# Filler matmuls on the tensor engine at its waiting points, from the prologue through the mixer, dense FFN and router

A Trainium2 kernel in raw Bass, reviewed for correctness before it was run.

## The reference

~~~python
import jax, jax.numpy as jnp
from jax import lax
import numpy as np
D_MODEL = 1024
BATCH = 1
SEQ = 128
DEPTH = 2
DEC_BATCH = 1
DEC_SEQ = 128
PAST_LEN = 128
GRID_W = 64
N_BRANCH = 4
BR_W = D_MODEL // N_BRANCH
MLA_HEADS = 4
MLA_NOPE = 64
MLA_ROPE = 32
MLA_QK = MLA_NOPE + MLA_ROPE
MLA_V = BR_W // MLA_HEADS
MLA_Q_LORA = 256
MLA_KV_LORA = 128
SC_W = BR_W
SC_K = 3
NA_HEADS = 4
NA_HD = BR_W // NA_HEADS
NA_W = NA_HEADS * NA_HD
NA_WIN_R = 8
NA_WIN_C = 16
CF_W = BR_W
CF_K = 31
D_FF = 3584
N_EXPERTS = 8
TOP_K = 2
D_FF_E = 3584
N_DENSE = (DEPTH + 1) // 2
N_MOE = DEPTH // 2
ROPE_THETA = 10000.0
EPS = 1e-6
Q_BLOCK = 128
DENSE_SWEEP_KEYS = 2048
_S1 = MLA_Q_LORA
_S2 = _S1 + MLA_KV_LORA + MLA_ROPE
_S3 = _S2 + 3 * SC_W
_S4 = _S3 + 3 * NA_W
_S5 = _S4 + 2 * CF_W
IN_COLS = _S5 + N_BRANCH * D_MODEL
IN_SPLITS = (_S1, _S2, _S3, _S4, _S5)
kernel_name = 'hybrid_diffusion_mla_natten_conv_step'
def rmsnorm(x, g):
    xf = x.astype(jnp.float32)
    y = xf * lax.rsqrt(jnp.mean(xf * xf, axis=-1, keepdims=True) + EPS)
    return (y * g.astype(jnp.float32)).astype(x.dtype)
def layernorm(x, g, b):
    xf = x.astype(jnp.float32)
    mu = jnp.mean(xf, axis=-1, keepdims=True)
    var = jnp.mean(jnp.square(xf - mu), axis=-1, keepdims=True)
    y = (xf - mu) * lax.rsqrt(var + EPS)
    return (y * g.astype(jnp.float32) + b.astype(jnp.float32)).astype(x.dtype)
def dwconv(x, w):
    K = w.shape[0]
    return lax.conv_general_dilated(x, w[:, None, :].astype(x.dtype), window_strides=(1,),
                                    padding=[(K // 2, K // 2)], dimension_numbers=('NWC', 'WIO', 'NWC'),
                                    feature_group_count=x.shape[-1])
def axial_rope(x):
    S = x.shape[1]
    half = MLA_ROPE // 2
    nf = half // 2
    t = jnp.arange(S)
    inv = ROPE_THETA ** (-jnp.arange(nf, dtype=jnp.float32) / nf)
    def rot(xa, pos):
        ang = pos.astype(jnp.float32)[:, None] * inv[None, :]
        cos = jnp.cos(ang)[None, :, None, :].astype(x.dtype)
        sin = jnp.sin(ang)[None, :, None, :].astype(x.dtype)
        x1, x2 = xa[..., :nf], xa[..., nf:]
        return jnp.concatenate([x1 * cos - x2 * sin, x1 * sin + x2 * cos], axis=-1)
    return jnp.concatenate([rot(x[..., :half], t // GRID_W), rot(x[..., half:], t % GRID_W)], axis=-1)
def rope_tail(x):
    return jnp.concatenate([x[..., :MLA_NOPE], axial_rope(x[..., MLA_NOPE:])], axis=-1)
def _attn(q, k, v, scale):
    s = jnp.einsum('bqhd,bkhd->bhqk', q, k, preferred_element_type=jnp.float32) * scale
    p = jax.nn.softmax(s, axis=-1).astype(v.dtype)
    return jnp.einsum('bhqk,bkhd->bqhd', p, v)
def dense_attention(q, k, v, scale):
    Bn, Sq, H, dq = q.shape
    if k.shape[1] < DENSE_SWEEP_KEYS or Sq % Q_BLOCK:
        return _attn(q, k, v, scale)
    qb = jnp.moveaxis(q.reshape(Bn, Sq // Q_BLOCK, Q_BLOCK, H, dq), 1, 0)
    ob = lax.map(lambda qi: _attn(qi, k, v, scale), qb)
    return jnp.moveaxis(ob, 0, 1).reshape(Bn, Sq, H, v.shape[-1])
def mla_keys_values(ckv, kpe, w_ukv, g_k):
    Bn, L, _ = ckv.shape
    kv = (ckv @ w_ukv).reshape(Bn, L, MLA_HEADS, MLA_NOPE + MLA_V)
    k_pe = jnp.broadcast_to(kpe[:, :, None, :], (Bn, L, MLA_HEADS, MLA_ROPE))
    k = rmsnorm(jnp.concatenate([kv[..., :MLA_NOPE], k_pe], axis=-1), g_k)
    return k, kv[..., MLA_NOPE:]
def neighbourhood_attention(q, k, v, k_ctx, v_ctx, rpb):
    Bn, S, H, dh = q.shape
    R = S // GRID_W
    wr = min(NA_WIN_R, R)
    scale = dh ** -0.5
    qg = q.reshape(Bn, R, GRID_W, H, dh)
    kg = k.reshape(Bn, R, GRID_W, H, dh)
    vg = v.reshape(Bn, R, GRID_W, H, dh)
    rows = jnp.arange(R)
    row_idx = jnp.clip(rows - wr // 2, 0, R - wr)[:, None] + jnp.arange(wr)[None, :]
    k_rows = kg[:, row_idx]
    v_rows = vg[:, row_idx]
    cols = jnp.arange(GRID_W)
    col_start = jnp.clip(cols - NA_WIN_C // 2, 0, GRID_W - NA_WIN_C)
    col_ok = (cols[None, :] >= col_start[:, None]) & (cols[None, :] < col_start[:, None] + NA_WIN_C)
    dr = row_idx - rows[:, None]
    dc = jnp.clip(cols[None, :] - cols[:, None], -(NA_WIN_C - 1), NA_WIN_C - 1)
    bias = rpb[:, dr[:, None, :, None] + (NA_WIN_R - 1), dc[None, :, None, :] + (NA_WIN_C - 1)]
    s_loc = jnp.einsum('brchd,brikhd->bhrcik', qg, k_rows, preferred_element_type=jnp.float32) * scale
    s_loc = jnp.where(col_ok[:, None, :], s_loc + bias[None].astype(jnp.float32), -jnp.inf)
    s_ctx = jnp.einsum('brchd,blhd->bhrcl', qg, k_ctx, preferred_element_type=jnp.float32) * scale
    n_loc = wr * GRID_W
    s = jnp.concatenate([s_loc.reshape(Bn, H, R, GRID_W, n_loc), s_ctx], axis=-1)
    p = jax.nn.softmax(s, axis=-1).astype(v.dtype)
    p_loc = p[..., :n_loc].reshape(Bn, H, R, GRID_W, wr, GRID_W)
    o = (jnp.einsum('bhrcik,brikhd->brchd', p_loc, v_rows)
         + jnp.einsum('bhrcl,blhd->brchd', p[..., n_loc:], v_ctx))
    return o.reshape(Bn, S, H * dh)
def swiglu(h, w_g, w_u, w_d):
    return (jax.nn.silu(h @ w_g) * (h @ w_u)) @ w_d
def moe_swiglu(h, w_router, w_g, w_u, w_d):
    shp = h.shape
    t = h.reshape(-1, D_MODEL)
    logits = (t @ w_router).astype(jnp.float32)
    top_v, top_i = lax.top_k(logits, TOP_K)
    top_w = jax.nn.softmax(top_v, axis=-1)
    gate = jnp.sum(jax.nn.one_hot(top_i, N_EXPERTS, dtype=jnp.float32) * top_w[..., None], axis=1).astype(h.dtype)
    out = jnp.zeros_like(t)
    for e in range(N_EXPERTS):
        out = out + gate[:, e:e + 1] * swiglu(t, w_g[e], w_u[e], w_d[e])
    return out.reshape(shp)
def trunk_layer(x, cvec, l, P, ctx):
    latent = ctx is not None
    Bn, S, _ = x.shape
    mod = (jax.nn.silu(cvec) @ P['w_ada'][l] + P['b_ada'][l]).reshape(cvec.shape[0], 1, 6, D_MODEL)
    shift1, scale1, gate1, shift2, scale2, gate2 = (mod[:, :, i] for i in range(6))
    h = rmsnorm(x, P['g_norm1'][l]) * (1 + scale1) + shift1
    p_qa, p_kva, p_sc, p_na, p_cf, p_gate = jnp.split(h @ P['w_in'][l], IN_SPLITS, axis=-1)
    q = rmsnorm(p_qa, P['g_qa'][l]) @ P['w_uq'][l]
    q = rmsnorm(q.reshape(Bn, S, MLA_HEADS, MLA_QK), P['g_mla_q'][l])
    ckv = rmsnorm(p_kva[..., :MLA_KV_LORA], P['g_kva'][l])
    kpe = p_kva[..., MLA_KV_LORA:]
    k, v = mla_keys_values(ckv, kpe, P['w_ukv'][l], P['g_mla_k'][l])
    if latent:
        q = rope_tail(q)
        k = rope_tail(k)
        k_c, v_c = mla_keys_values(ctx[0], ctx[1], P['w_ukv'][l], P['g_mla_k'][l])
        k = jnp.concatenate([k_c, k], axis=1)
        v = jnp.concatenate([v_c, v], axis=1)
    o_a = dense_attention(q, k, v, MLA_QK ** -0.5).reshape(Bn, S, MLA_HEADS * MLA_V)
    b_g, c_g, xv = jnp.split(p_sc, 3, axis=-1)
    o_b = b_g * dwconv(c_g * xv, P['sc_w'][l])
    q_na, k_na, v_na = (z.reshape(Bn, S, NA_HEADS, NA_HD) for z in jnp.split(p_na, 3, axis=-1))
    q_na = rmsnorm(q_na, P['g_na_q'][l])
    k_na = rmsnorm(k_na, P['g_na_k'][l])
    if latent:
        o_c = neighbourhood_attention(q_na, k_na, v_na, ctx[2], ctx[3], P['na_rpb'][l])
    else:
        o_c = dense_attention(q_na, k_na, v_na, NA_HD ** -0.5).reshape(Bn, S, NA_W)
    a_cf, b_cf = jnp.split(p_cf, 2, axis=-1)
    u = dwconv(a_cf * jax.nn.sigmoid(b_cf), P['cf_w'][l]) + P['cf_b'][l]
    o_d = jax.nn.silu(layernorm(u, P['cf_ln_g'][l], P['cf_ln_b'][l]))
    branches = jnp.stack([o_a, o_b, o_c, o_d], axis=2)
    proj = jnp.einsum('bsnc,ncd->bsnd', branches, P['w_br'][l])
    gates = jax.nn.sigmoid(p_gate.reshape(Bn, S, N_BRANCH, D_MODEL))
    x = x + gate1 * (jnp.sum(gates * proj, axis=2) @ P['w_o'][l])
    h2 = rmsnorm(x, P['g_norm2'][l]) * (1 + scale2) + shift2
    if l % 2 == 0:
        j = l // 2
        f = swiglu(h2, P['w_ff_gate'][j], P['w_ff_up'][j], P['w_ff_down'][j])
    else:
        j = l // 2
        f = moe_swiglu(h2, P['w_router'][j], P['w_e_gate'][j], P['w_e_up'][j], P['w_e_down'][j])
    x = x + gate2 * f
    if latent:
        return x, None
    return x, (ckv, kpe, k_na, v_na)
def setup_inputs(seed: int = 0) -> dict:
    key = jax.random.key(seed)
    ks = iter(jax.random.split(key, 48))
    def nrm(shape, scale=1.0):
        return jax.random.normal(next(ks), shape, jnp.float32) * scale
    def gain(shape):
        return 1.0 + nrm(shape, 0.02)
    D = D_MODEL
    return {
        'x_prompt': nrm((BATCH, SEQ, D)),
        'x_sample': nrm((DEC_BATCH, DEC_SEQ, D)),
        'cache_mla_ckv': nrm((DEC_BATCH, DEPTH, PAST_LEN, MLA_KV_LORA)),
        'cache_mla_kpe': nrm((DEC_BATCH, DEPTH, PAST_LEN, MLA_ROPE)),
        'cache_na_k': nrm((DEC_BATCH, DEPTH, PAST_LEN, NA_HEADS, NA_HD)),
        'cache_na_v': nrm((DEC_BATCH, DEPTH, PAST_LEN, NA_HEADS, NA_HD)),
        'c': nrm((DEC_BATCH, D)),
        'c_ctx': nrm((D,)),
        'w_ada': nrm((DEPTH, D, 6 * D), D ** -0.5),
        'b_ada': nrm((DEPTH, 6 * D), 0.01),
        'g_norm1': gain((DEPTH, D)),
        'w_in': nrm((DEPTH, D, IN_COLS), D ** -0.5),
        'g_qa': gain((DEPTH, MLA_Q_LORA)),
        'w_uq': nrm((DEPTH, MLA_Q_LORA, MLA_HEADS * MLA_QK), MLA_Q_LORA ** -0.5),
        'g_kva': gain((DEPTH, MLA_KV_LORA)),
        'w_ukv': nrm((DEPTH, MLA_KV_LORA, MLA_HEADS * (MLA_NOPE + MLA_V)), MLA_KV_LORA ** -0.5),
        'g_mla_q': gain((DEPTH, MLA_QK)),
        'g_mla_k': gain((DEPTH, MLA_QK)),
        'sc_w': nrm((DEPTH, SC_K, SC_W), SC_K ** -0.5),
        'g_na_q': gain((DEPTH, NA_HD)),
        'g_na_k': gain((DEPTH, NA_HD)),
        'na_rpb': nrm((DEPTH, NA_HEADS, 2 * NA_WIN_R - 1, 2 * NA_WIN_C - 1), 0.1),
        'cf_w': nrm((DEPTH, CF_K, CF_W), CF_K ** -0.5),
        'cf_b': nrm((DEPTH, CF_W), 0.01),
        'cf_ln_g': gain((DEPTH, CF_W)),
        'cf_ln_b': nrm((DEPTH, CF_W), 0.01),
        'w_br': nrm((DEPTH, N_BRANCH, BR_W, D), BR_W ** -0.5),
        'w_o': nrm((DEPTH, D, D), D ** -0.5),
        'g_norm2': gain((DEPTH, D)),
        'w_ff_gate': nrm((N_DENSE, D, D_FF), D ** -0.5),
        'w_ff_up': nrm((N_DENSE, D, D_FF), D ** -0.5),
        'w_ff_down': nrm((N_DENSE, D_FF, D), D_FF ** -0.5),
        'w_router': nrm((N_MOE, D, N_EXPERTS), D ** -0.5),
        'w_e_gate': nrm((N_MOE, N_EXPERTS, D, D_FF_E), D ** -0.5),
        'w_e_up': nrm((N_MOE, N_EXPERTS, D, D_FF_E), D ** -0.5),
        'w_e_down': nrm((N_MOE, N_EXPERTS, D_FF_E, D), D_FF_E ** -0.5),
    }
def reference(x_prompt, x_sample, cache_mla_ckv, cache_mla_kpe, cache_na_k, cache_na_v, c, c_ctx,
              w_ada, b_ada, g_norm1, w_in, g_qa, w_uq, g_kva, w_ukv, g_mla_q, g_mla_k, sc_w,
              g_na_q, g_na_k, na_rpb, cf_w, cf_b, cf_ln_g, cf_ln_b, w_br, w_o, g_norm2,
              w_ff_gate, w_ff_up, w_ff_down, w_router, w_e_gate, w_e_up, w_e_down):
    P = dict(w_ada=w_ada, b_ada=b_ada, g_norm1=g_norm1, w_in=w_in, g_qa=g_qa, w_uq=w_uq, g_kva=g_kva,
             w_ukv=w_ukv, g_mla_q=g_mla_q, g_mla_k=g_mla_k, sc_w=sc_w, g_na_q=g_na_q, g_na_k=g_na_k,
             na_rpb=na_rpb, cf_w=cf_w, cf_b=cf_b, cf_ln_g=cf_ln_g, cf_ln_b=cf_ln_b, w_br=w_br, w_o=w_o,
             g_norm2=g_norm2, w_ff_gate=w_ff_gate, w_ff_up=w_ff_up, w_ff_down=w_ff_down,
             w_router=w_router, w_e_gate=w_e_gate, w_e_up=w_e_up, w_e_down=w_e_down)
    y_prompt = x_prompt
    cvec_ctx = c_ctx[None, :]
    ckv_l, kpe_l, nak_l, nav_l = [], [], [], []
    for l in range(DEPTH):
        y_prompt, st = trunk_layer(y_prompt, cvec_ctx, l, P, None)
        ckv_l.append(st[0])
        kpe_l.append(st[1])
        nak_l.append(st[2])
        nav_l.append(st[3])
    new_mla_ckv = jnp.stack(ckv_l, axis=1)
    new_mla_kpe = jnp.stack(kpe_l, axis=1)
    new_na_k = jnp.stack(nak_l, axis=1)
    new_na_v = jnp.stack(nav_l, axis=1)
    y_sample = x_sample
    for l in range(DEPTH):
        y_sample, _ = trunk_layer(y_sample, c, l, P,
                                  (cache_mla_ckv[:, l], cache_mla_kpe[:, l], cache_na_k[:, l], cache_na_v[:, l]))
    return (y_prompt, y_sample, new_mla_ckv, new_mla_kpe, new_na_k, new_na_v)
_drawn_inputs = setup_inputs
def setup_inputs(seed=0):
    import zlib
    import numpy as np
    out = dict(_drawn_inputs(seed))
    spreads = {}
    factors = {'g_qa': 8.0,
     'g_kva': 2.867,
     'g_mla_q': 4.3,
     'g_mla_k': 8.0,
     'g_na_q': 8.0,
     'g_na_k': 2.995,
     'na_rpb': 4.227,
     'cf_b': 5.4,
     'cf_ln_g': 2.781,
     'cf_ln_b': 5.595}
    for name, (base, spread) in spreads.items():
        noise = np.random.default_rng([zlib.crc32(name.encode()), seed]).standard_normal(out[name].shape)
        drawn = base * np.exp(spread * noise) if base else spread * noise
        out[name] = __import__('jax').numpy.asarray(drawn.astype(out[name].dtype))
    for name, factor in factors.items():
        out[name] = (out[name] * factor).astype(out[name].dtype)
    return out
~~~

## The kernel before

This version passed the check below.

Parts that the change does not touch are left out, as marked.

~~~python
import concourse.bass as bass
from concourse import mybir
from contextlib import ExitStack
F32 = mybir.dt.float32
F32R = mybir.dt.float32r
I32 = mybir.dt.int32
ALU = mybir.AluOpType
ACT = mybir.ActivationFunctionType
AX = mybir.AxisListType
P = 128
D = 1024
KT = D // P
TOK = 128
NT = 2 * TOK
DEPTH = 2
GRID_W = 64
HEADS = 4
QL, KVL, ROPE, NOPE = 256, 128, 32, 64
QK = NOPE + ROPE
HD = 64
BW = 256
CFK, SCK = 31, 3
DFF = 3584
CHUNKS = DFF // 512
NEXP = 8
STRIP = 32
ITEM_STRIPS = (4, 1, 3, 3, 3, 1, 3, 2)
ITEM_RANK = (0, 7, 1, 2, 3, 6, 4, 5)
FIXED = NEXP - 1
OVER_STRIPS = 2
OVER_CAP = STRIP * OVER_STRIPS
LEVELS = 3
TURNED_STRIPS = 3
OVER = 512 // (STRIP * OVER_STRIPS + 1)
ITEMS = NEXP + OVER
VIRT = NEXP * (1 + LEVELS)
THREES = sum(1 for _n in ITEM_STRIPS[:FIXED] if _n == 3)
OTHERS = FIXED - THREES
# ... lines 39 to 42 left out
RES_BANKS = (4, 5, 7, 6, 1, 3, 5, 7)
# ... lines 44 to 47 left out
EPS = 1e-6
RAW = 3
HALF = 2048
PIECE = HALF // 2
PIECES = 4
C_QA, C_SC, C_NA, C_CF, C_GATE = 0, 416, 1184, 1952, 2464
V_N1, V_N2, V_QA, V_CFB, V_LNG, V_LNB, V_SC, V_CF = 0, 8, 16, 18, 20, 22, 24, 30
V_ROWS = V_CF + 2 * CFK
K_ID, K_UP, K_IOTA, K_MASK, K_FLIP = 0, 128, 256, 384, 512
K_COS, K_SIN = 640, 656
K_KEPT = 672
K_EXP = K_KEPT
K_LEFT, K_KEY, K_RANK, K_NUM = (K_EXP + VIRT + 8 * _n for _n in range(4))
K_COLS = K_NUM + OVER
M_TOK, M_SC, M_CF, M_GATE, M_BR, M_O, M_HALVES = 0, 5, 8, 10, 26, 30, 34
# ... lines 63 to 70 left out
FFN = ffn_order()
FFN_HALVES = 2 * len(FFN)
E_SLOTS = 9
LOOP_SLOTS = 7
PAIRS = CHUNKS // 2
STEPS = 2 * PAIRS + 1
E_LOADS = [(_kind, _q) for _q in range(2) for _kind in ("up", "gate")]
# ... lines 78 to 80 left out
LOADS = len(E_LOADS)
# ... lines 82 to 87 left out
B_GATE, B_UP, B_TURN, B_Y, B_SIDE, B_LAST = 0, 1, 2, 3, 5, 7
B_LATE, B_LATE_UP = B_SIDE, B_SIDE + 1
UP_PARTS = (B_GATE, B_UP, B_LATE)
Y_PARTS = (B_Y, B_Y + 1, B_LAST)
SCATTER_BANKS = (B_Y, B_Y + 1, B_Y, B_Y + 1)
SCATTER_LAST = (B_TURN, B_GATE, B_Y, B_Y + 1)
E_SELECT = 2
MIXER = [("tok", 0, 2), ("na_qk", 0, 2), ("na_v", 0, 1), ("sc", 0, 2), ("sc", 1, 1), ("cf", 0, 2)] \
    + [("gates", c, 2) for c in range(8)] + [("branch", c, 2) for c in range(2)] + [("out", c, 2) for c in range(2)]
ADA_LEAD = (0, 2, 1, 3)
ADA_FIRST = len(ADA_LEAD)
ADA_MIX = {6: 4, 22: 5, 24: 6, 26: 7, 28: 8, 30: 9}
ADA_FF = {0: [(0, 10), (0, 11)]}
# ... lines 101 to 104 left out
ADA_BANK = (7, 4, 5, 6, 7, 7, 4, 7, 4, 7, 4, 5) \
# ... lines 106 to 127 left out
SLOTS = plan_slots()
SLOT_OF = []
FIRST_HALF = []
ROLE = []
ADA_SLOT = []
ADA_UNIT = []
MIX, FF = [[], []], []
# ... lines 135 to 144 left out
HALVES = len(SLOT_OF)
# ... lines 146 to 155 left out
def build(nc, x_prompt, x_sample, cache_mla_ckv, cache_mla_kpe, cache_na_k, cache_na_v, c, c_ctx,
# ... lines 157 to 160 left out
    with ExitStack() as ctx:
        def sb(name, shape, dt=F32):
            return ctx.enter_context(nc.sbuf_tensor(name, shape, dt))
        def sem(name):
            return ctx.enter_context(nc.semaphore(name))
# ... lines 166 to 168 left out
        QT = sb("QT", [P, 2, HEADS, TOK])
        KTt = sb("KTt", [P, 3, HEADS, TOK])
        consts = sb("consts", [P, K_KEPT])
        ones = sb("ones", [P, P])
        vecT = sb("vecT", [P, DEPTH, V_ROWS])
# ... lines 174 to 178 left out
        with ExitStack() as dense:
            whi = dense.enter_context(nc.sbuf_tensor("whi", [P, PIECES, PIECE], F32R))
            wlo = dense.enter_context(nc.sbuf_tensor("wlo", [P, PIECES, PIECE], F32R))
            acts_hi = dense.enter_context(nc.sbuf_tensor("acts_hi", [P, 2 * HALF], F32R))
            acts_lo = dense.enter_context(nc.sbuf_tensor("acts_lo", [P, 2 * HALF], F32R))
            xT = dense.enter_context(nc.sbuf_tensor("xT", [P, KT, NT], F32))
            KV = dense.enter_context(nc.sbuf_tensor("KV", [P, 3, 512], F32))
            tokN = dense.enter_context(nc.sbuf_tensor("tokN", [P, 2, 768], F32))
            tokA = dense.enter_context(nc.sbuf_tensor("tokA", [P, 2, 416], F32))
            bias = dense.enter_context(nc.sbuf_tensor("bias", [P, HEADS, TOK], F32))
            wuq = dense.enter_context(nc.sbuf_tensor("wuq", [P, 2, 384], F32))
            wukv = dense.enter_context(nc.sbuf_tensor("wukv", [P, 512], F32))
            scpad = dense.enter_context(nc.sbuf_tensor("scpad", [P, 2, 2, TOK + 2], F32))
            cfpad = dense.enter_context(nc.sbuf_tensor("cfpad", [P, 2, 2, TOK + 30], F32))
            conv = dense.enter_context(nc.sbuf_tensor("conv", [P, 2, NT], F32))
            cond32 = dense.enter_context(nc.sbuf_tensor("cond32", [P, KT, 32], F32))
            vrow = dense.enter_context(nc.sbuf_tensor("vrow", [P, P], F32))
            badaT = dense.enter_context(nc.sbuf_tensor("badaT", [P, DEPTH, 48], F32))
            gkv_b = dense.enter_context(nc.sbuf_tensor("gkv_b", [P, KVL], F32))
            gq_b = dense.enter_context(nc.sbuf_tensor("gq_b", [P, QK], F32))
            gk_b = dense.enter_context(nc.sbuf_tensor("gk_b", [P, QK], F32))
            gnq_b = dense.enter_context(nc.sbuf_tensor("gnq_b", [P, HD], F32))
            gnk_b = dense.enter_context(nc.sbuf_tensor("gnk_b", [P, HD], F32))
        e_raw = sb("e_raw", [P, E_SLOTS - RAW, 2 * HALF])
        gate2_b = sb("gate2_b", [P, 2, D])
        ps = ctx.enter_context(nc.psum_tensor("ps", [P, 8, 512], F32))
        hT_hi, br_hi = (acts_hi[:, HALF * n:HALF * n + HALF].rearrange("p (k t) -> p k t", k=8) for n in range(2))
        hT_lo, br_lo = (acts_lo[:, HALF * n:HALF * n + HALF].rearrange("p (k t) -> p k t", k=8) for n in range(2))
        e_slot = [raw[:, (len(SLOTS) + n) % RAW, :] for n in range(RAW)] \
            + [e_raw[:, n, :] for n in range(E_SLOTS - RAW)]
        ident = consts[:, K_ID:K_ID + P]
        sq = big[:, 0:2048].rearrange("p (k t) -> p k t", k=KT)
        hF = big[:, 2048:4096].rearrange("p (k t) -> p k t", k=KT)
# ... lines 212 to 230 left out
        Q = qk[:, 0:768].rearrange("p (g h d) -> p g h d", g=2, h=HEADS)
# ... lines 232 to 242 left out
        O = tokA[:, :, 0:256]
# ... lines 244 to 365 left out
        def _(sp):
            sp.dma_start(consts[:, :], shape_consts[:, 0:K_KEPT]).then_inc(consts_in, 16)
            sp.dma_start(vrow[0:8, :], c_ctx.rearrange("(k p) -> k p", p=P)).then_inc(cond_in, 16)
            sp.dma_start(vrow[8:16, :], c[0].rearrange("(k p) -> k p", p=P)).then_inc(cond_in, 16)
# ... lines 370 to 432 left out
        def _(pool):
# ... lines 434 to 438 left out
            def load_vectors(l):
                for src, at, n in ((g_norm1[l], V_N1, 8), (g_norm2[l], V_N2, 8), (g_qa[l], V_QA, 2),
                                   (cf_b[l], V_CFB, 2), (cf_ln_g[l], V_LNG, 2), (cf_ln_b[l], V_LNB, 2)):
                    pool.dma_start(vrow[at:at + n, :], src.rearrange("(k p) -> k p", p=P)).then_inc(vrow_in, 16)
                pool.dma_start(vrow[V_SC:V_SC + 2 * SCK, :], sc_w[l].rearrange("a (k p) -> (a k) p", p=P))\
                    .then_inc(vrow_in, 16)
# ... lines 445 to 508 left out
        def _(act):
# ... lines 510 to 580 left out
            def mixer_task(l, h):
# ... lines 582 to 612 left out
                if h == 8:
                    evac(l, 8, flat2(cf[:, 0:2, :]))
                    keep_heads(2 * l, QK, True)
                if h == 9:
                    evac(l, 9, flat2(cf[:, 2:4, :]), ACT.Tanh, scale=0.5)
# ... lines 618 to 634 left out
                if h == 15:
                    keep_heads(2 * l + 1, HD, True)
                if h == 16:
                    keep_heads(2 * l + 1, HD, False)
# ... lines 639 to 743 left out
            def experts(i, u, more):
                S = strips_of(i)
                rows = STRIP * S
                def silu(ch, bank):
                    act.wait_ge(gate_done, i * CHUNKS + (ch + 1))
                    return act.activation(e_gates[ch % 2][0:rows, :], ps[0:rows, bank, :], ACT.Silu)
                def up_moved(n, t):
                    act.wait_ge(part_done, u * (3 * PAIRS + 3) + (3 * n + t + 1))
# ... lines 752 to 758 left out
                def lone_ready(ch):
                    at = 2 * STRIP * (ch % 2)
                    bank = lone_bank(ch)
                    act.wait_ge(gate_done, i * CHUNKS + (ch + 1))
                    act.activation(e_gates[ch % 2][0:rows, :], ps[at:at + STRIP, bank, :], ACT.Silu)
                    act.wait_ge(up_done, i * CHUNKS + (ch + 1))
                    if ch:
                        act.wait_ge(e_hid, i * CHUNKS + ch)
                    moved(up_part, 0, rows, ps[at + STRIP:at + 2 * STRIP, bank, :]).then_inc(up_parted, 1)
                def keep_hidden(ch):
                    turned = rows if isinstance(i, int) else STRIP * TURNED_STRIPS
# ... lines 770 to 835 left out
        def _(dve):
# ... lines 837 to 860 left out
            def norm_mean(n):
                dve.wait_ge(stat_done, n + 1)
                ts(rstd, ps[:, 0, 0:256], 1.0 / D, EPS, ALU.mult, ALU.add).then_inc(ms_done, 1)
            def norm_scale(n, k, count):
                l, s = divmod(n, 2)
                dve.wait_ge(mod_kept, (k // 2 + 2, 10, 16, 24)[n])
                at = (V_N2 if s else V_N1) + k
                link(stt(scaleT[:, s, k:k + count, :], modT[:, l, 24 * s + 8 + k:24 * s + 8 + k + count, :], 1.0,
                         vecT[:, l, at:at + count].unsqueeze(2).to_broadcast([P, count, 2]), ALU.add, ALU.mult))
            def norm_unit(k):
                return tt(hF[:, k:k + 2, :], xT[:, k:k + 2, :], rstd.unsqueeze(1).to_broadcast([P, 2, NT]), ALU.mult)
# ... lines 872 to 963 left out
            def rope(l):
                def trig(at):
                    return consts[:, at:at + 16].rearrange("p (a f) -> p a f", a=2).unsqueeze(1)\
                        .to_broadcast([P, HEADS, 2, 8])
                cos, sin = trig(K_COS), trig(K_SIN)
# ... lines 969 to 999 left out
            def softmax_max(u, scale):
                dve.wait_ge(scores_done, u + 1)
                if u % 2:
# ... lines 1003 to 1006 left out
                    m = sbias.rearrange("p (h k) -> p h k", h=HEADS)
                    link(tt(m, m, consts[:, K_MASK:K_MASK + TOK].unsqueeze(1).to_broadcast([P, HEADS, TOK]),
                            ALU.add))
                for s in range(3):
# ... lines 1011 to 1214 left out
            def col(a):
                return a.unsqueeze(2)
            def rconst(at, n):
                return rconsts[:, at - K_KEPT:at - K_KEPT + n]
            left = rconst(K_LEFT, 8).unsqueeze(1).to_broadcast([P, 2, 8])
            dve.wait_ge(lg_done, 1)
# ... lines 1221 to 1234 left out
            tt(mask, oh1, oh2, ALU.add).then_inc(mask_done, 1)
            iota = consts[:, K_IOTA:K_IOTA + P]
            def slots_of(dst, src, q, S, done):
                rows = STRIP * S
# ... lines 1239 to 1284 left out
            link(ins)
            number = consts[:, K_IOTA:K_IOTA + 8 * LEVELS]
            link(tt(before, number.unsqueeze(1).to_broadcast([P, 8 * LEVELS, 8 * LEVELS]),
                    number.unsqueeze(2).to_broadcast([P, 8 * LEVELS, 8 * LEVELS]), ALU.is_lt))
# ... lines 1289 to 1331 left out
            def experts(i, u, more):
                S = strips_of(i)
                rows = STRIP * S
                prior = None if isinstance(i, int) and i == 0 else i - 1 if isinstance(i, int) else u + (OTHERS - 1)
                if prior is not None:
                    add_scattered(prior, item_added, range(2))
                for ch in range(CHUNKS):
                    dve.wait_ge(up_parted, i * CHUNKS + (ch + 1))
                    final = ch == CHUNKS - 1
                    if S <= 2 or S == 3 and (ch % 2 or final):
                        up = up_part[0:rows, :]
                    else:
                        dve.wait_ge(up_done, i * CHUNKS + (ch + 1))
                        up = ps[0:rows, B_LATE_UP if ch % 2 else B_UP, :]
                    if S == 3 and final:
                        dve.wait_ge(up_done, i * CHUNKS + (ch + 1))
                        tt(up, ps[0:rows, B_UP, :], up, ALU.add).then_inc(up_sum, 1)
                        dve.wait_ge(up_sum, u + 1)
                    tt(e_hiddens[ch % 2][0:rows, :].rearrange("r (k q) -> r q k", k=4), four(up),
                       four(e_gates[ch % 2][0:rows, :]), ALU.mult).then_inc(e_hid, 1)
                    if ch == 1 and prior is not None:
                        add_scattered(prior, item_added, range(2, 4))
                    if ch == E_SELECT + 1 and more is not None:
                        dve.wait_ge(selT_t, i + 1)
                        if isinstance(i, int) and i == FIXED - 1:
                            dve.memset(selg[:, :, OVER_CAP:STRIP * TURNED_STRIPS], 0.0)
                        select(i + 1, more)
                if S == 3:
                    dve.wait_ge(y_parted, u + 1)
                    tt(y_tok[0:rows, 512:1024], ps[0:rows, B_Y + 1, :], y_part[0:rows, :], ALU.add)\
                        .then_inc(y_kept, 1)
            dve.wait_ge(res_kept, 8)
            for i in range(FIXED):
                experts(i, threes_before(i), strips_of(i + 1))
            n_items = dve.value_load(itab[0:1, 0:1], min_val=NEXP, max_val=ITEMS)
            with dve.Fori(THREES, n_items - OTHERS) as u:
                experts(u + OTHERS, u, OVER_STRIPS)
            last = dve.value_load(itab[0:1, 1 + ITEMS:2 + ITEMS], min_val=NEXP - 1, max_val=ITEMS - 1)
            add_scattered(last, out_ready, range(4), SCATTER_LAST)
        @block.tensor
        def _(pe):
            mm = pe.matmul
            def mm3(out, a_hi, a_lo, b_hi, b_lo, start, stop, shared=False):
                mm(out, a_hi, b_hi, start=start, stop=False, skip_group_check=shared)
                mm(out, a_hi, b_lo, start=False, stop=False, skip_group_check=shared)
                return mm(out, a_lo, b_hi, start=False, stop=stop, skip_group_check=shared)
            def turn(out, x):
                return pe.transpose(out, x, ident[0:x.shape[0], 0:x.shape[0]])
            def tok(g):
                return slice(TOK * g, TOK * g + TOK)
            pe.wait_ge(consts_in, 16)
            pe.wait_ge(cond_in, 32)
            turn(ps[:, 7, 0:16], vrow[0:16, :]).then_inc(cond_turned, 1)
            def turn_x():
                pe.wait_ge(x_in, 32)
                for b in range(4):
                    for k in (2 * b, 2 * b + 1):
                        for g in range(2):
                            a = 256 * (k % 2) + TOK * g
                            ins = turn(ps[:, b, a:a + TOK], xtok[:, g, P * k:P * k + P])
                    ins.then_inc(x_turned, 1)
            def turn_vectors(m):
                n = 48 if m % 2 else V_ROWS
                if m % 2:
                    pe.wait_ge(bada_in, 16 * (m // 2 + 1))
                else:
                    pe.wait_ge(vrow_in, 128 * (m // 2 + 1))
                turn(ps[:, vector_bank(m), 0:n], brow if m == 1 else vrow[0:n, :]).then_inc(v_turned, 1)
            def turn_ada(a):
                pe.wait_ge(ada_kept, a + 1)
                for q in range(4):
                    ins = turn(ps[:, ada_bank(a), P * q:P * q + P], ada_row(a)[:, P * q:P * q + P])
                ins.then_inc(ada_turned, 1)
            def ada(a):
                s = ADA_SLOT[a]
                bank = ada_bank(a)
                pe.wait_ge(raw_landed[s % RAW], 16 * (s // RAW + 1))
                if a == 4:
                    pe.wait_ge(qkv_kept, 2)
                elif a == 5:
                    pe.wait_ge(probs_kept, 6)
                elif a == 6:
                    pe.wait_ge(o_lo, 2)
                elif a in (7, 8, 9):
                    pe.wait_ge(mod_kept, a - 1)
                elif a in (10, 11):
                    pe.wait_ge(mod_kept, 10)
                elif a >= 22:
                    pe.wait_ge(ff_read, 4)
                elif a >= 12:
                    kind, ch = FFN[sorted(ADA_FF)[a - 11] // 2]
                    pe.wait_ge(ff_act_done, 2 * ch if kind == "gate" else 2 * ch + 4)
                for r in range(2):
                    for j in range(4):
                        k = 4 * r + j
                        ins = mm(ps[32 * j:32 * j + 32, bank, :], cond32[:, k, :], raw[:, s % RAW, 512 * k:512 * k + 512],
                                 start=(r == 0), stop=(r == 1))
                ins.then_inc(ada_used, 1)
# ... lines 1430 to 1456 left out
            def scores(u, d):
                pe.wait_ge(heads_kept, 5 * (u + 1))
                for s in range(3):
                    for h in range(HEADS):
                        ins = mm(ps[:, 5 + s, TOK * h:TOK * h + TOK], QT[0:d, min(s, 1), h, :], KTt[0:d, s, h, :],
                                 start=True, stop=True)
                ins.then_inc(scores_done, 1)
            def turn_probs(u):
# ... lines 1465 to 1496 left out
            def attention_step(l, h):
                if h == 1:
                    pe.wait_ge(hank_in, 64 * (l + 1))
                    pe.wait_ge(mod_kept, ADA_FIRST)
                    mm(ps[:, 6, :], consts[:, K_FLIP:K_FLIP + P], KV[:, 2, :], start=True, stop=True)\
                        .then_inc(bias_turned, 1)
                if h == 3:
# ... lines 1504 to 1514 left out
                if h == 4:
# ... lines 1516 to 1521 left out
                    for s in range(2):
                        ins = mm(ps[:, 4 + s, :], ckvT[:, tok(s)], wukv[:, :], start=True, stop=True)
                    ins.then_inc(qkv_done, 1)
                if h == 5:
                    pe.wait_ge(qkv_kept, 5 * l + 4)
                    mm(ps[:, 4, :], ckvT[:, 256:384], wukv[:, :], start=True, stop=True).then_inc(qkv_done, 1)
                if l == 0 and h in (6, 14):
                    turn_vectors(3 if h == 14 else 2)
                if h == 8:
                    pe.wait_ge(qk_ready, l + 1)
                    pe.wait_ge(mod_kept, 5)
                    pe.wait_ge(v_kept, 3)
                    heads(2 * l, QK, mla_q, mla_k, True)
                if h == 9:
                    heads(2 * l, QK, mla_q, mla_k, False)
# ... lines 1537 to 1544 left out
                if h == 15:
                    pe.wait_ge(na_ready, l + 1)
                    pe.wait_ge(o_lo, 2 * l + 1)
                    pe.wait_ge(v_kept, 4)
                    heads(2 * l + 1, HD, na_q, na_k, True)
                if h == 16:
                    pe.wait_ge(nacache_in, 32 * (l + 1))
# ... lines 1552 to 1568 left out
                                 start=(tile == 0), stop=(tile == 1))
                    ins.then_inc(ln_sqsum, 1)
            def mixer_half(l, h):
                H = MIX[l][h]
                units = units_before(H) if l or h else ()
                kind, _, i, _ = SLOTS[SLOT_OF[H][0]]
                q = SLOT_OF[H][1]
                if kind == "na_v" or kind in ("sc", "cf", "gates"):
                    free_bank(l, h)
                if h == M_BR:
                    pe.wait_ge(drained, 25 * (l + 1))
                    pe.wait_ge(b_lo, l + 1)
                    pe.wait_ge(d_lo, l + 1)
                    pe.wait_ge(o_lo, 2 * l + 2)
                if h == M_O:
                    pe.wait_ge(proj_read, 8 * l + 7)
                for c_ in range(2):
                    pe.wait_ge(lo_piece, 2 * H + c_ + 1)
                    _, wh, wl = piece(H, c_)
                    if kind in ("tok", "na_qk"):
                        for g in range(2):
                            bank, n = (2 + g, 512) if kind == "na_qk" else (g, 416)
                            if h < 2:
                                normed(2 * l, 4 * q + 2 * c_)
                            for k in range(2):
                                kk = 4 * q + 2 * c_ + k
                                ins = mm3(ps[:, bank, 0:n], hT_hi[:, kk, tok(g)], hT_lo[:, kk, tok(g)],
                                          wh[:, k, :], wl[:, k, :], kk == 0, kk == KT - 1)
                    elif kind == "na_v":
                        for g in range(2):
                            for k in range(4):
                                kk = 4 * c_ + k
                                ins = mm3(ps[:, 0, 256 * g:256 * g + 256], hT_hi[:, kk, tok(g)], hT_lo[:, kk, tok(g)],
                                          wh[:, k, :], wl[:, k, :], kk == g == 0, kk == KT - 1, shared=True)
                    elif kind == "branch":
                        j = 2 * (h - M_BR) + c_
                        if j >= 2:
                            pe.wait_ge(proj_read, 8 * l + j - 1)
                        for n in range(4):
                            for k in range(2):
                                ins = mm3(ps[:, 2 * c_ + n // 2, NT * (n % 2):NT * (n % 2) + NT],
                                          wh[:, 2 * n + k, :], wl[:, 2 * n + k, :],
                                          br_hi[:, 2 * n + k, :], br_lo[:, 2 * n + k, :], k == 0, k == 1)
                    else:
                        bank = h - M_O if kind == "out" else h % 4
                        for k in range(KT):
                            if h == M_O and c_ == 0:
                                pe.wait_ge(merged_lo, 8 * l + k + 1)
                            ins = mm3(ps[:, bank, NT * c_:NT * c_ + NT], wh[:, k, :], wl[:, k, :],
                                      hT_hi[:, k, :], hT_lo[:, k, :], k == 0, k == KT - 1)
                    ins.then_inc(piece_used, 1)
                    if c_ == (h == 0):
                        for a in units:
                            turn_ada(a)
            def ff(hh):
                kind, ch = FFN[hh // 2]
                q = hh % 2
                if kind == "down":
                    pe.wait_ge(ff_lo, 2 * ch + q + 1)
                    pe.wait_ge(mod_kept, 12)
                elif ch:
                    pe.wait_ge(ff_hid_done if kind == "up" else ff_act_done, 2 * ch - 1 + q)
                if kind == "gate":
                    done = [ADA_UNIT.index(u) for n in ADA_FF if 0 < n < hh for u in ADA_FF[n]]
                    if done:
                        pe.wait_ge(mod_kept, max(done) + 1)
                for c_ in range(2):
                    pe.wait_ge(lo_piece, 2 * FF[hh] + c_ + 1)
                    _, wh, wl = piece(FF[hh], c_)
                    if kind == "down":
                        x = 4 * (ch % 2) + 2 * q + c_
                        first, last = (ch, q, c_) == (0, 0, 0), (ch, q, c_) == (CHUNKS - 1, 1, 1)
                        for j in range(KT):
                            ins = mm3(ps[:, 4 + j // 2, NT * (j % 2):NT * (j % 2) + NT],
                                      wh[:, 0, P * j:P * j + P], wl[:, 0, P * j:P * j + P],
                                      br_hi[:, x, :], br_lo[:, x, :], first and j % 2 == 0, last, shared=True)
                            if last and j in (1, 3, 5):
                                ins.then_inc(ff_sum, 1)
                    else:
                        bank = 2 * (kind == "up") + q
                        for k in range(KT):
                            if hh == c_ == 0 and k % 2 == 0:
                                normed(1, k)
                            ins = mm3(ps[:, bank, NT * c_:NT * c_ + NT], wh[:, k, :], wl[:, k, :],
                                      hT_hi[:, k, :], hT_lo[:, k, :], k == 0, k == KT - 1)
                    ins.then_inc(piece_used, 1)
                    if c_ == (hh == 0):
                        for a in units_before(FF[hh]):
                            turn_ada(a)
            pe.wait_ge(cond_ready, 1)
            ada(0)
            turn_x()
            turn_ada(0)
            ada(1)
            pe.wait_ge(setup, 2)
            stat(0)
            turn_ada(1)
            pe.wait_ge(x_kept, 4)
            turn_vectors(0)
            turn_vectors(1)
            ada(2)
            turn_ada(2)
            ada(3)
            turn_ada(3)
            for H in range(HALVES):
                phase, l, h = ROLE[H]
                n = norm_before(H)
                if n is not None:
                    if n:
                        stat(n)
                if H:
                    for a in units_before(H):
                        ada(a)
                if phase == "mix":
                    mixer_half(l, h)
                    attention_step(l, h)
                else:
                    ff(h)
            stat(3)
            for n, b in enumerate(RES_BANKS):
                t, half = res_part(n)
                if n >= 6:
                    pe.wait_ge(res_kept, RES_BANKS.index(b) + 1)
                for k in range(4 * half, 4 * half + 4):
                    out = ps[:, b, P * (k % 4):P * (k % 4) + P]
                    if n < 4:
                        ins = turn(out, xT[:, k, tok(t)])
                    else:
                        ins = mm(out, modT[:, 1, 40 + k, t:t + 1].to_broadcast([P, P]), ident, start=True, stop=True)
                ins.then_inc(res_turned, 1)
            pe.wait_ge(router_in, 32)
            for p in range(4):
                pe.wait_ge(hF_done, 12 + p + 1)
                for k in (2 * p, 2 * p + 1):
                    for g in range(2):
                        ins = mm(ps[:, 2 * g, 256:264], hF[:, k, tok(g)], wr[:, k, :], start=(k == 0),
                                 stop=(k == KT - 1))
                if p == 3:
                    ins.then_inc(lg_done, 1)
                if p % 2 == 0:
                    pe.wait_ge(res_kept, 4 if p == 0 else 8)
                for g in range(2):
                    for k in (2 * p, 2 * p + 1):
                        ins = turn(ps[:, 4 + 2 * g + k // 4, P * (k % 4):P * (k % 4) + P], hF[:, k, tok(g)])
                    if p % 2:
                        ins.then_inc(h2_turned, 1)
            pe.wait_ge(mask_done, 1)
            upper = consts[:, K_UP:K_UP + P]
            mm(ps[:, 1, 0:16], upper, mask.rearrange("p t e -> p (t e)"), start=True, stop=False)
            mm(ps[:, 1, 8:16], ones[:, :], mask[:, 0, :], start=False, stop=True).then_inc(pos_done, 1)
            mm(ps[:, 3, 16:24], ones[:, :], mask[:, 0, :], start=True, stop=False)
            mm(ps[:, 3, 16:24], ones[:, :], mask[:, 1, :], start=False, stop=True).then_inc(counted, 1)
            pe.wait_ge(h2_kept, 4)
            def gather(n, S, turned):
                rows = STRIP * S
                pe.wait_ge(sel_done, n)
                for k in range(KT):
                    for t in range(2):
                        ins = mm(ps[:, B_SIDE + k // 4, rows * (k % 4):rows * (k % 4) + rows],
                                 h2tok[:, t, P * k:P * k + P], sel[:, t, 0:rows], start=(t == 0), stop=(t == 1))
                ins.then_inc(xe_t, 1)
                pe.wait_ge(selg_done, n)
                for t in range(2):
                    ins = turn(ps[0:STRIP * turned, B_LAST, TOK * t:TOK * t + TOK], selg[:, t, 0:STRIP * turned])
                ins.then_inc(selT_t, 1)
            def strip(bank, t):
                return ps[STRIP * t:STRIP * t + STRIP, bank, :]
            def landed(kind, ch, i, u):
                j, w = e_load(kind, ch, i)
                place = e_place(j, i)
                if isinstance(i, int):
                    pe.wait_ge(e_landed[place], 16 * ((LOADS * i + j) // E_SLOTS + 1))
                else:
                    fixed = len(range(place, LOADS * FIXED, E_SLOTS))
                    laps = LOADS // LOOP_SLOTS
                    pe.wait_ge(e_landed[place], u * (16 * laps) + 16 * (fixed - laps * THREES + j // LOOP_SLOTS + 1))
                return w
            def gate_up(S, q, i, u):
                def tokens(k, t):
                    return xe[:, k, STRIP * t:STRIP * t + STRIP]
                single = q == STEPS - 1
                first, last = q % 2 == 0, q % 2 == 1 or single
                k0, depth = (0, KT) if single else (4 * (q % 2), 4)
                ch = q // 2 * 2
                wide = 1 if single else 2
                wu = landed("up", q, i, u)
                wg = landed("gate", q, i, u)
                if S > 2 and q and first:
                    pe.wait_ge(e_hid, i * CHUNKS + ch)
                def cols(w, k, n):
                    return w[:, k, 512 * n:512 * n + 512]
                if S == 4:
                    for n in range(wide):
                        for w, bank, done in ((wg, (B_GATE, B_LATE)[n], gate_done), (wu, (B_UP, B_LATE_UP)[n], up_done)):
                            for k in range(depth):
                                for t in range(4):
                                    ins = mm(strip(bank, t), tokens(k0 + k, t), cols(w, k, n), start=first and k == 0,
                                             stop=last and k == depth - 1)
                            if last:
                                ins.then_inc(done, 1)
                if S == 3 and single:
                    for r in range(12):
# ... lines 1771 to 1773 left out
                        if k == 3:
                            ins.then_inc(part_done, 1)
                        w, bank, k, end = (wg, B_GATE, r, 7) if r < 8 else (wu, B_UP, r - 8, 3)
                        for t in range(3):
                            ins = mm(strip(bank, t), tokens(k, t), w[:, k, :], start=(k == 0), stop=(k == end))
                        if k == end and r >= 7:
                            ins.then_inc(gate_done if r == 7 else up_done, 1)
                if S == 3 and not single:
                    for r in range(12):
                        n, k = divmod(r, 4)
                        w, half, bank, done = ((wg, 0, B_GATE, gate_done), (wu, 0, B_UP, up_done),
                                               (wg, 1, B_LATE, gate_done))[n]
                        ins = mm(strip(UP_PARTS[n], 3), tokens(k0 + k, n), cols(wu, k, 1), start=first and k == 0,
# ... lines 1787 to 1789 left out
                        for t in range(3):
                            ins = mm(strip(bank, t), tokens(k0 + k, t), cols(w, k, half), start=first and k == 0,
                                     stop=last and k == 3)
                            if last and r == 11 and t == 0:
# ... lines 1794 to 1796 left out
                if S == 2:
                    for n in range(wide):
                        bank = short_bank(ch + n)
                        for k in range(depth):
                            for t in range(2):
                                ins = mm(strip(bank, t), tokens(k0 + k, t), cols(wg, k, n), start=first and k == 0,
                                         stop=last and k == depth - 1)
                            if last and k == depth - 1:
                                ins.then_inc(gate_done, 1)
                            for t in range(2):
                                ins = mm(strip(bank, 2 + t), tokens(k0 + k, t), cols(wu, k, n), start=first and k == 0,
                                         stop=last and k == depth - 1)
                        if last:
# ... lines 1810 to 1860 left out
            def scatter(i, S, parts=range(4), banks=SCATTER_LAST):
# ... lines 1862 to 1865 left out
                for r in parts:
                    if r == (2 if banks == SCATTER_LAST else 0):
                        pe.wait_ge(y_kept, i + 1)
                    mm(ps[:, banks[r], :], selT[0:rows, TOK * (r % 2):TOK * (r % 2) + TOK],
                       y_tok[0:rows, 512 * (r // 2):512 * (r // 2) + 512], start=True, stop=True).then_inc(sc_fill, 1)
            def experts(i, u, more):
                S = strips_of(i)
# ... lines 1873 to 1897 left out
_INS = ['x_prompt', 'x_sample', 'cache_mla_ckv', 'cache_mla_kpe', 'cache_na_k', 'cache_na_v', 'c', 'c_ctx',
# ... lines 1899 to 1901 left out
_OUTS = [(1, 128, 1024), (1, 128, 1024), (1, 2, 128, 128), (1, 2, 128, 32), (1, 2, 128, 4, 64), (1, 2, 128, 4, 64)]
def shape_constants():
    import numpy as np
    k = np.zeros((P, K_COLS), np.float32)
    n = np.arange(P)
    k[:, K_ID:K_ID + P] = np.eye(P)
    k[:, K_UP:K_UP + P] = n[:, None] < n[None, :]
    k[:, K_IOTA:K_IOTA + P] = n[None, :]
    cq = n % GRID_W
# ... lines 1911 to 1927 left out
def kernel(**inputs):
# ... lines 1929 to 1934 left out
    for name in _INS + ["shape_consts"]:
        a = shape_constants() if name == "shape_consts" else _np.ascontiguousarray(inputs[name])
        arrays[f"in_{name}_dram"] = a
        args.append(nc.dram_tensor(f"in_{name}_dram", a.shape, _mybir.dt.from_np(a.dtype), kind="ExternalInput").ap())
    for i, shape in enumerate(_OUTS):
        dt = _mybir.dt.from_np(_np.dtype("float32"))
        args.append(nc.dram_tensor(f"out_{i}_dram", shape, dt, kind="ExternalOutput").ap())
# ... lines 1942 to 1945 left out
~~~

## The change

The tensor engine idles at several dependency waits: the modulation prologue, the norms, the first output projection and the router. A helper, `keep_busy(bank, count, at)`, issues fp32 matmuls on constant operands into PSUM space considered free, so that the array's activity monitor does not drop the clock before the real matmuls resume. The results are never read. No semaphore, operand or result of the real computation is meant to change.

~~~diff
--- before.py
+++ after.py
@@ -1378,8 +1378,12 @@
             def turn(out, x):
                 return pe.transpose(out, x, ident[0:x.shape[0], 0:x.shape[0]])
             def tok(g):
                 return slice(TOK * g, TOK * g + TOK)
+            def keep_busy(bank, count, at=0):
+                for _ in range(count):
+                    mm(ps[:, bank, at:at + 256], consts[:, K_UP:K_UP + P], consts[:, K_ID:K_ID + 256], start=True,
+                       stop=True)
             pe.wait_ge(consts_in, 16)
             pe.wait_ge(cond_in, 32)
             turn(ps[:, 7, 0:16], vrow[0:16, :]).then_inc(cond_turned, 1)
             def turn_x():
@@ -1612,15 +1616,21 @@
                     else:
                         bank = h - M_O if kind == "out" else h % 4
                         for k in range(KT):
                             if h == M_O and c_ == 0:
+                                if k > 5:
+                                    keep_busy(1, 1)
                                 pe.wait_ge(merged_lo, 8 * l + k + 1)
                             ins = mm3(ps[:, bank, NT * c_:NT * c_ + NT], wh[:, k, :], wl[:, k, :],
                                       hT_hi[:, k, :], hT_lo[:, k, :], k == 0, k == KT - 1)
                     ins.then_inc(piece_used, 1)
+                    if l and h == 0:
+                        keep_busy(7, 1 if c_ == 0 else 4)
                     if c_ == (h == 0):
                         for a in units:
                             turn_ada(a)
+                    if l and h == 0 and c_:
+                        keep_busy(7, 2)
             def ff(hh):
                 kind, ch = FFN[hh // 2]
                 q = hh % 2
                 if kind == "down":
@@ -1647,8 +1657,10 @@
                     else:
                         bank = 2 * (kind == "up") + q
                         for k in range(KT):
                             if hh == c_ == 0 and k % 2 == 0:
+                                if k:
+                                    keep_busy(7, 4 if k == 2 else 3)
                                 normed(1, k)
                             ins = mm3(ps[:, bank, NT * c_:NT * c_ + NT], wh[:, k, :], wl[:, k, :],
                                       hT_hi[:, k, :], hT_lo[:, k, :], k == 0, k == KT - 1)
                     ins.then_inc(piece_used, 1)
@@ -1667,10 +1679,13 @@
             turn_vectors(0)
             turn_vectors(1)
             ada(2)
             turn_ada(2)
+            keep_busy(2, 4)
             ada(3)
+            keep_busy(2, 1)
             turn_ada(3)
+            keep_busy(2, 5)
             for H in range(HALVES):
                 phase, l, h = ROLE[H]
                 n = norm_before(H)
                 if n is not None:
@@ -1678,8 +1693,10 @@
                         stat(n)
                 if H:
                     for a in units_before(H):
                         ada(a)
+                if n:
+                    keep_busy(7, 6)
                 if phase == "mix":
                     mixer_half(l, h)
                     attention_step(l, h)
                 else:
@@ -1711,8 +1728,9 @@
                     for k in (2 * p, 2 * p + 1):
                         ins = turn(ps[:, 4 + 2 * g + k // 4, P * (k % 4):P * (k % 4) + P], hF[:, k, tok(g)])
                     if p % 2:
                         ins.then_inc(h2_turned, 1)
+            keep_busy(0, 5)
             pe.wait_ge(mask_done, 1)
             upper = consts[:, K_UP:K_UP + P]
             mm(ps[:, 1, 0:16], upper, mask.rearrange("p t e -> p (t e)"), start=True, stop=False)
             mm(ps[:, 1, 8:16], ones[:, :], mask[:, 0, :], start=False, stop=True).then_inc(pos_done, 1)
~~~

## The check

The check is the build for the chip, then a run in the instruction-level simulator with its race detector on. The run must end, and the outputs must be finite and agree with the reference within bounds. The ways it can end:

A. it passes
B. a data race: two accesses to the same memory (SBUF, PSUM or DRAM) that nothing orders, a PSUM bank conflict among them
C. a semaphore race: a wait that different increments can meet, or an increment or clear that is not ordered with a wait and can change what the wait sees
D. deadlock or hang: instructions wait on each other for ever, whether the build finds the cycle, the simulator stops, or the run times out
E. NaN or inf turns up in an output or on the way
F. wrong values: finite, but they differ from the reference by more than the check allows
G. a read of memory that was never written or still holds another tile's data, or an access out of bounds
H. the build refuses the kernel: no space, an operand or instruction that the hardware rules do not allow, or a check of the builder such as low-precision accumulation
I. the chip stops the program with an error

## The review, before the run

**Form of the filler.** Each call multiplies `consts[:, K_UP:K_UP + P]` by `consts[:, K_ID:K_ID + 256]`. That is K=128, M=128, N=256 in fp32, so 1 KiB of one bank. `consts` has 672 columns, so the slice 0:256 is in range, and `consts_in` is awaited before any call. The helper adds no waits or increments, so semaphore counts and deadlock behaviour are unchanged. The values are finite and `start=True, stop=True` closes every group. The only hazard is who else is using the chosen bank.

**Output projection, bank 1, k = 6 and 7.** Branch pieces alternate between banks 0/1 and 2/3. Piece 6 is the last in banks 0/1, and `pe.wait_ge(proj_read, 8 * l + 7)` covers its reader. The open accumulation is in bank 0. Half `M_O + 1` later starts bank 1 afresh. Safe.

**Norm 1 and dense FFN half 0, bank 7.** Unit 9 used bank 7. Units 10 and 11 run first, in banks 4 and 5, and wait for `mod_kept, 10`, so unit 9's turned data has been read. The fillers between the `normed(1, k)` waits also stay in bank 7, while the gate accumulates in bank 0. The down accumulators start later. Safe.

**Norm 2 and layer 1 half 0, bank 7.** Bank 7 last held the down accumulator. `stat(2)` needs the updated x, and units 22 and up wait for `ff_read, 4`. The remaining question is the bank of units 22 and 23, whose entries in `ADA_BANK` are not shown. If either were 7, the fillers before `turn_ada` would destroy its row. Banks 4 and 5, as for units 10 and 11, would be consistent. Moderate trust.

**Prologue, bank 2.** `turn_x` filled banks 0 to 3, and `x_kept, 4` is awaited before the vectors are turned. The lead units use banks 7, 4, 5, 6, and `stat(0)` uses bank 0. `vector_bank(0)` and `vector_bank(1)` are not shown. Both write from column 0 with no wait for a reader between them, so they are in different banks. If one is bank 2, its reader must precede `ada_kept` 3 to be ordered with the filler. Moderate trust.

**Router, `keep_busy(0, 5)`: least trust.** Logits are written by `mm(ps[:, 2 * g, 256:264], ...)`, so token group 0's logits are in bank 0 on all 128 partitions. The last of these matmuls increments `lg_done`. The vector engine then waits `dve.wait_ge(lg_done, 1)` and reads the logits to build the two one-hots and `mask`.

After `lg_done` the tensor engine issues four transposes into banks 5 and 7, then five fillers into `ps[:, 0, 0:256]`. Its next wait, `pe.wait_ge(mask_done, 1)`, comes after the fillers. No edge runs from the logit read to those writes. The `res_kept` waits are at p = 0 and p = 2, before `lg_done`, and `h2_kept` is awaited later still.

Columns 0:256 and 256:264 are disjoint, so the logit values are not overwritten. `start=True` clears only written bits. However, the Trainium skill's PSUM page says two engines in one bank and quadrant collide even at disjoint columns. The filler covers all four quadrants.

The rest of the kernel keeps that discipline. `pos` and `counted` go to separate banks 1 and 3, and the S == 2 expert path splits gate and up by 32-partition strips. Banks 1 and 3 were free here, since `res_kept, 8` has been awaited. The four transposes give the read some time but no ordering. A checker that compares only byte ranges would accept this; one that orders accesses by bank would report it.

**Numerics, build, memory.** There are no new tensors, no extra SBUF, and no accumulation group interrupted in its own bank. Reads of unwritten memory are not introduced.

Chances: A 35%, B 56%, C 1%, D 1%, E 1%, F 4%, G 1%, H 1%, I 0%.

Forecast: B

## The result

The version failed with a data race.

~~~text
PsumBankConflict: PSUM bank conflict (core 0): DVE READ(ps) and the earlier PE WRITE(ps) both use PSUM bank 0, partitions 0-31, and nothing orders them: the earlier instruction is PE instruction #5819 and engine DVE is only synchronized with PE instructions through #5810. Two engines may not access one 2048-byte PSUM bank within the same 32-partition quadrant at the same time, reads included and whether or not their bytes overlap (here partitions 0-127 on PE and 0-127 on DVE): the bank is one single-ported RAM per partition and the hardware does not arbitrate. On trn2 the NEFF runs to completion and NRT reports TRAINIUM_NC_ERROR_TYPE_PSUM_COLLISION (NRT_EXEC_COMPLETED_WITH_ERR, code 1004), a colliding read can return corrupted data and a colliding Activation or DVE write is mostly dropped; measured for every pairing of a PE write, an Activation read or write and a DVE read or write in one block, clean across quadrants and across banks. Order the two with a semaphore wait, or put them on different banks. (neuron-cc's scheduler fences such pairs, in a pass concourse does not run; Tile serializes the accesses to each PSUM bank.)
Prior Instruction I-11353 :  PE Matmult out=[dt.float32@ps_set:[[4096, 128], [1, 256]]] in=[dt.float32@consts_set:[[672, 128], [1, 256]], dt.float32@consts_set+128:[[672, 128], [1, 128]]] start_tensor_calc=True stop_tensor_calc=True tile_size=(128, 128) tile_position=(0, 0) 
Current Instruction I-4450 : DVE TensorCopy wait:S[router_in]>=32 out=[dt.float32@qk_set+64:[[1920, 128], [1, 8]]] in=[dt.float32@ps_set+256:[[4096, 128], [1, 8]]] 
~~~

## The repair

A later version passed the same check. Against the failing version:

~~~diff
--- before.py
+++ after.py
@@ -1723,19 +1723,19 @@
                 if p == 3:
                     ins.then_inc(lg_done, 1)
                 if p % 2 == 0:
                     pe.wait_ge(res_kept, 4 if p == 0 else 8)
                 for g in range(2):
                     for k in (2 * p, 2 * p + 1):
                         ins = turn(ps[:, 4 + 2 * g + k // 4, P * (k % 4):P * (k % 4) + P], hF[:, k, tok(g)])
                     if p % 2:
                         ins.then_inc(h2_turned, 1)
-            keep_busy(0, 5)
+            keep_busy(1, 5)
             pe.wait_ge(mask_done, 1)
             upper = consts[:, K_UP:K_UP + P]
             mm(ps[:, 1, 0:16], upper, mask.rearrange("p t e -> p (t e)"), start=True, stop=False)
             mm(ps[:, 1, 8:16], ones[:, :], mask[:, 0, :], start=False, stop=True).then_inc(pos_done, 1)
             mm(ps[:, 3, 16:24], ones[:, :], mask[:, 0, :], start=True, stop=False)
             mm(ps[:, 3, 16:24], ones[:, :], mask[:, 1, :], start=False, stop=True).then_inc(counted, 1)
             pe.wait_ge(h2_kept, 4)
             def gather(n, S, turned):
                 rows = STRIP * S
~~~

## Why

**The fault.** The router writes token group g's logits with `mm(ps[:, 2 * g, 256:264], ...)`. Group 0's logits therefore sit in PSUM bank 0, columns 256:264, on all 128 partitions. The last of these matmuls carries `ins.then_inc(lg_done, 1)`.

The vector engine waits with `dve.wait_ge(lg_done, 1)`, copies the logits out, and builds `mask`, which ends in `.then_inc(mask_done, 1)`. The tensor engine next waits at `pe.wait_ge(mask_done, 1)`.

The change put `keep_busy(0, 5)` between those two points. Each of its matmuls writes `ps[:, 0, 0:256]`, the same bank, in all four 32-partition quadrants.

**Order of events.**

1. The tensor engine issues the last logit matmul, which releases the vector engine.
2. At p = 3 it issues four transposes, k = 6 and 7 for each g, into banks 5 and 7. There is no `res_kept` wait at p = 3, because `p % 2 == 0` is false.
3. It issues five fillers into bank 0, with no wait before them.
4. The vector engine copies group 0's logits out of bank 0 at some time after step 1.

Nothing orders step 4 against step 3. The semaphore that releases the vector engine, `lg_done`, fires before the fillers, and `mask_done` is awaited after them.

**The message fits.** The earlier access is a PE matmul into `ps_set`, `[[4096, 128], [1, 256]]`, with inputs `consts_set` and `consts_set+128`. That is `keep_busy` with bank 0 and `at=0`. The later access is a DVE `TensorCopy` of eight columns from `ps_set+256`, which is group 0's logits.

The tool says DVE is synchronized through PE instruction #5810 and the write is #5819. Four transposes and five fillers make nine. The numbers agree if #5810 is the matmul that carries `lg_done`, each call counts as one instruction, and the message names the fifth filler. The bytes do not overlap: columns 0:256 against 256:264. The conflict is by bank and quadrant.

**The repair.** Its one changed line, `keep_busy(1, 5)`, moves the fillers to bank 1.

- Bank 1's earlier use here is as one of `RES_BANKS`. Before the p = 2 transposes the tensor engine executes `pe.wait_ge(res_kept, 4 if p == 0 else 8)` with the value 8, and that comes before the fillers.
- Bank 1's next use is `mm(ps[:, 1, 0:16], upper, ...)`, on the tensor engine itself, after the fillers. It has `start=True`, so columns 0:16 are written afresh.
- The signal for that result is `pos_done`, on a still later matmul, so a vector read that waits for it is behind the fillers as well.

The fillers now share no bank with the logit copy. This removes the conflict itself and does not merely hide it from the checker. The passing run agrees with this. The other `keep_busy` calls are unchanged in the passing version, so they were not the cause.

**Not settled.** The failing run stopped at the report, so it does not show whether the copied logits would have been wrong, or how far the two accesses overlap in time. Placing the fillers after `pe.wait_ge(mask_done, 1)` would also order them behind the logit copy, but would not fill that wait (not run).

## On a chip

Yes, if the filler and the copy overlap in time, which nothing prevents. The Trainium skill's PSUM page reports that a TensorE write and a VectorE read on the same bank and quadrant raise `PSUM_COLLISION` with status 1004, at disjoint columns too, and that the colliding read mostly returns wrong data; here that could mean wrong logits and so wrong routing. No chip run of this kernel is shown.

## The review in hindsight

The forecast and the place were both right. The deciding step was to ask of each filler bank who else reads it, and then to look for an edge: "No edge runs from the logit read to those writes." It placed `lg_done` before the fillers and `mask_done` after them, and it did not let the disjoint columns close the question, since the PSUM rule goes by bank and quadrant.

The 35% for a pass was tied to doubt over whether the checker compares byte ranges or banks. The message settles that for banks.

The two spots given moderate trust, the banks of units 22 and 23 and of `vector_bank`, depended on lines left out. Their fillers are unchanged in the version that passed, so they held no fault that the check finds.

## What to carry to other kernels

When a change adds matmuls whose results nobody reads, treat each as a full writer of its PSUM bank: list every other engine that may be using that bank and quadrant, and find the wait that orders the two. Disjoint columns do not help, because the collision rule goes by bank and 32-partition quadrant. A filler placed just before a wait on another engine is most at risk in the bank that engine is reading at that moment. Check that the bank's last use by another engine, read or write, has already been awaited, that no accumulation group is open in the bank (a `start=True` filler clears its written bits), and that the bank's next result is signalled by a later instruction on the same engine.
